# A change to a kernel

A Trainium2 kernel in raw Bass. Each change is traced through the code before it is run; then its result is given, and at the end why.

## The inputs

From the reference program:

~~~python
D_MODEL = 1024
BATCH = 1
SEQ = 512
DEPTH = 1
MEM_LEN = 256
MLA_HEADS = 8
QK_NOPE = 64
QK_ROPE = 32
V_HEAD = 64
Q_LORA = 256
KV_LORA = 256
ROPE_THETA = 10000.0
Q_BLOCK = 128
S5_GROUP_CH = 16
S5_WIDTH = 512
S5_GROUPS = S5_WIDTH // S5_GROUP_CH
S5_STATE = 64
DT_MIN = 1e-3
DT_MAX = 1e-1
XATTN_HEADS = 4
XATTN_HEAD_DIM = 128
N_EXPERTS = 64
TOP_K = 8
N_EXPERT_GROUPS = 8
TOPK_GROUPS = 4
EXPERT_FF = 256
SHARED_FF = 256
ROUTED_SCALE = 2.5
MOE_BLOCK = 128
LN_EPS = 1e-5
RMS_EPS = 1e-6
DEEPNORM_ALPHA = (2.0 * DEPTH) ** 0.25
DEEPNORM_BETA = (8.0 * DEPTH) ** -0.25
IN_SIZES = (Q_LORA, KV_LORA, QK_ROPE, S5_WIDTH, D_MODEL, D_MODEL)
IN_WIDTH = sum(IN_SIZES)
IN_OFFSETS = tuple(int(v) for v in np.cumsum(IN_SIZES)[:-1])
_first_inputs = first_inputs
_narrow_inputs = first_inputs
D_MIX = D_MODEL
D_A = D_MIX // 2
D_B = D_MIX - D_A
HEAD_DIM = 64
H_A = D_A // HEAD_DIM
H_B = D_B // HEAD_DIM
N_KV = 2
GQA = H_B // N_KV
D_KV = N_KV * HEAD_DIM
CHUNK = 128
N_GATES = 3
def setup_inputs(seed=0):
    out = dict(first_inputs(seed))
    for name, value in second_inputs(seed + 1).items():
        if name != "x":
            out[name + "_2"] = value
    return out
def setup_inputs(seed=0):
    import zlib
    import numpy as np
    out = dict(_drawn_inputs(seed))
    spreads = {}
    factors = {}
    for name, (base, spread) in spreads.items():
        noise = np.random.default_rng([zlib.crc32(name.encode()), seed]).standard_normal(out[name].shape)
        drawn = base * np.exp(spread * noise) if base else spread * noise
        out[name] = __import__('jax').numpy.asarray(drawn.astype(out[name].dtype))
    for name, factor in factors.items():
        out[name] = (out[name] * factor).astype(out[name].dtype)
    return out
~~~

## The kernel

This version passes the check below. Parts that the changes do not touch are left out, as marked.

~~~python
from contextlib import ExitStack
import numpy as np
import concourse.bass as bass
from concourse import mybir
F32 = mybir.dt.float32
I32 = mybir.dt.int32
U32 = mybir.dt.uint32
ALU = mybir.AluOpType
ACT = mybir.ActivationFunctionType
AX = mybir.AxisListType.X
P = 128
T = 512
NT = T // P
D = 1024
KD = D // P
NMEM = 256
H1, NOPE, ROPE = 8, 64, 32
# ... lines 18 to 27 left out
NW = 8
# ... lines 29 to 69 left out
OWN_BANKS = {"kc": (7,), "memT": (7,), "s5y": (7,), "s2": (0, 1, 2, 3), "pt2": (4, 5), "o2": (6, 7), "fd": (6, 7, 0, 2, 1, 3, 4, 5),
# ... lines 71 to 74 left out
        self.n, self.read, self.by, self.where, self.before = {}, {}, {}, {}, {}
# ... lines 76 to 108 left out
GM_LAST = GM_AT[max(GM_AT)]
def psum_order():
    o = []
    add = lambda name, i, by: o.append((name, i, by))
    def s5_in(i):
        add("s5r", i, "dve")
        add("s5i", i, "dve")
    def s5_out(i):
        if i % 4 == 3:
            add("s5y", i // 4, "dve")
    for i in range(4):
        add("u", i, "act")
    for t in range(NT):
        add("hqkv", t, "act")
        s5_in(t)
    s5_out(0)
    add("krope", 0, "dve")
    s5_out(1)
    add("gm", GM_FIRST, "act")
    for c in range(4):
        add("hT", c, "act")
    for h in range(H1):
        add("q", h, "dve")
        if h % 3 == 0:
            s5_in(4 + h // 3)
        if h % 3 == 1:
            s5_out(2 + h // 3)
    for c in range(4):
        add("kn", c, "act")
    for t in range(NT):
        add("v", t, "act")
    for h in range(H1 + 2):
# ... lines 141 to 150 stand in the diff
            for qt in range(NT):
                add("pt", 4 * (h - 1) + qt, "act" if qt % 2 else "dve")
        if h == H1:
            s5_in(15)
        if h <= H1:
            s5_out(5 + h)
    for m in range(KD):
        add("ym", m, "dve")
        if m in (1, 4):
            s5_out(14 + m // 4)
    for c in range(4):
        add("memT", c, "act")
    for i in range(8):
        add("mix", i, "dve")
    for h in range(XH):
        add("kx", h, "act")
    for t in range(2):
        add("vx", t, "act")
    for c in range(KD):
        add("x1T", c, "act" if c % 2 else "dve")
    for h in range(XH):
        add("xq", h, "act")
    for h in range(XH + 2):
        if h < XH:
            for qt in range(NT):
                add("xs", 4 * h + qt, "act")
        if h >= 2:
            add("xo", h - 2, "act")
        if 1 <= h <= XH:
            for qt in range(NT):
                add("xpt", 4 * (h - 1) + qt, "act" if qt % 2 else "dve")
    for i in range(8):
# ... lines 183 to 192 left out
    for i in range(8):
        add("sd", i, "dve")
    for t in range(NT):
        if t == 0:
            add("hT2", 0, "act")
            add("hT2", 1, "act")
        add("uv", 2 * t, "act")
        if t + 1 < NT:
            add("hT2", 2 * t + 2, "act")
            add("hT2", 2 * t + 3, "act")
        add("uv", 2 * t + 1, "act")
    for c in range(2):
        add("kc", c, "dve")
    for t in range(NT):
        add("vs", t, "act")
    for h in range(8):
        add("sv", h, "dve")
    for c in range(4):
        add("ck", c, "act")
    for c in range(4):
        add("aT", c, "act")
    add("kcc", 0, "act")
    add("vcc", 0, "act")
    for qt in range(NT):
        add("sc", qt, "dve")
    for i in range(8):
        add("woa", i, "dve")
    for qt in range(NT):
        add("pct", qt, "dve")
    for m in range(4):
        add("s2", m, "dve")
    for w in range(NW + 2):
# ... lines 225 to 239 stand in the diff
                add("s2", 8 * (w + 1) + m, "dve")
        if w >= 2 and w % 2 == 1:
            add("o2", (w - 3) // 2, "act")
        if 1 <= w <= NW:
            add("pt2", 5 * (w - 1) + 4, "act")
        if w + 1 < NW:
            for m in range(2, 4):
                add("s2", 8 * (w + 1) + m, "dve")
    add("sb", 0, "dve")
    for i in range(6):
        add("wob", i, "dve")
    for i in range(4):
        add("h4T", i, "act")
    for i in range(6, 8):
        add("wob", i, "dve")
    for i in range(4, 8):
        add("h4T", i, "act" if i % 2 else "dve")
    for p in DOWN_PARTS:
        for t in range(2):
            add("fd", 2 * DOWN_PARTS.index(p) + t, "act" if p == "p1" else "dve")
    return o
G_UNITS = 3 * KD // 2
Z_UNITS = 3
F0 = G_UNITS + Z_UNITS
SIGS = KD
def panel_plan():
    p = [("u", i, ("u", i)) for i in range(4)]
    p += [("hqkv", i, ("hqkv", 3)) for i in range(4)]
    p += [("krope", 0, ("krope", 0)), ("gm", GM_FIRST, ("gm", GM_FIRST))]
    p += [("q", i, ("q", 4 * i + 3)) for i in range(2)]
    p += [("kn", 0, ("kn", 3)), ("v", 0, ("v", 3))]
    p += [("gm", m, ("gm", m)) for m in GM_AT.values()]
# ... lines 272 to 275 left out
    p += [("mix", k, ("mix", 7)) for k in range(8)]
# ... lines 277 to 282 left out
    for what, c0, z in (("zq", 0, 0), ("kc", 0, None), ("zq", 2, 1), ("ksw", 0, 2), ("kc", 1, None)):
        p += [(what, c0, (what, c0))] if z is None else [(what, c0 + j, ("unit", G_UNITS + z)) for j in range(2)]
# ... lines 285 to 296 left out
def host_stream(w):
# ... lines 298 to 319 left out
    ks = np.concatenate([kr[:, half:], kr[:, :half]], 1)
    krope = np.concatenate([kr, kr, ks, ks], 1)
    qh = []
    for h in range(H1):
# ... lines 324 to 326 left out
    ukv = w_ukv.reshape(256, H1, 128)
# ... lines 328 to 332 left out
    c2 = {n: w2[:, off + 128 * j:off + 128 * (j + 1)] for j, n in enumerate(("kc", "vc", "ks", "vs", "kw", "vw"))}
# ... lines 334 to 340 left out
    make = {
# ... lines 342 to 346 left out
        "mix": lambda i: rows(w["w_out"][0], i, 0, D), "kx": lambda i: a_panel(w["w_xkv"][0], i * P),
# ... lines 348 to 350 left out
        "kc": lambda i: a_panel(c2[("kc", "vc")[i]], 0), "ksw": lambda i: a_panel(c2[("ks", "kw")[i]], 0),
# ... lines 352 to 439 left out
def build(nc, a, out, scratch):
    plan = Plan(psum_order(), 8)
    with ExitStack() as ctx:
# ... lines 443 to 446 left out
        bank = [ctx.enter_context(nc.psum_tensor(f"bank{i}", [P, 512], F32)) for i in range(8)]
        def tile(name, i):
            return bank[plan.where[name, i]]
# ... lines 450 to 469 left out
        def fm(slab, k, at=0):
            return slab[:, at + k * T:at + (k + 1) * T]
# ... lines 472 to 512 left out
        merged = slab2
        gm_home = {m: fm(slab9, 3) if m == GM_FIRST else fm(merged, m) for m in range(KD)}
# ... lines 515 to 623 left out
        READ = {p: i for i, p in enumerate(("p2", "p6", "p5 first", "p7", "p5", "p3", "p4"))}
# ... lines 625 to 661 left out
        def g_weights(n):
            q, kind = n // 3, n % 3
            if kind == 0:
                return [panel("gs", 2 * q + i)[:, 512 * j:512 * j + 512] for i in range(2) for j in range(2)]
            at = 512 * (kind - 1)
            return [panel("glu", 2 * q + i)[:, at + 256 * j:at + 256 * j + 256] for i in range(2) for j in range(2)]
# ... lines 668 to 699 left out
        dve_evac = sem("dve_evac")
# ... lines 701 to 712 left out
        merged_ready = sem("merged_ready")
# ... lines 714 to 738 left out
        unit_part, unit_kept, unit_read = sem("unit_part"), sem("unit_kept"), sem("unit_read")
# ... lines 740 to 752 left out
        def panel(what, i):
            n = panel_at[what, i]
            return ring[:, slot(n) * PW_:(slot(n) + 1) * PW_]
# ... lines 756 to 865 left out
        def _(pe):
            closed = [0]
            def free(name, i):
                key = plan.before[name, i]
                if key:
                    pe.wait_ge(act_evac if plan.by[key] == "act" else dve_evac, plan.done(*key))
            def close(mm, name, i):
                closed[0] += 1
                assert plan.full(name, i) == closed[0], (name, i, closed)
                mm.then_inc(psum_full, 1)
            def evac(name, i):
                pe.wait_ge(act_evac if plan.by[name, i] == "act" else dve_evac, plan.done(name, i))
            def need(what, i):
                n = panel_at[what, i]
                pe.wait_ge(landed[slot(n)], 16 * uses(n))
            def product(name, i, lhs, rhs, dst=None, new=True, last=True):
                if new:
                    free(name, i)
# ... lines 884 to 886 left out
                if last:
                    close(mm, name, i)
                return mm
            def turn(name, i, blocks, parts=P):
                free(name, i)
                for j, x in enumerate(blocks):
                    mm = nc.tensor.transpose(tile(name, i)[0:parts, j * P:(j + 1) * P], x, ident)
                close(mm, name, i)
            def mcols(what, i, kn, at=0):
                p = panel(what, i)
                return [p[:, (at + k) * P:(at + k + 1) * P] for k in range(kn)]
            def s5_in(i):
                r = slice(32 * (i % 4), 32 * (i % 4) + 32)
                for name, m in (("s5r", b_re), ("s5i", b_im)):
                    product(name, i, [m[r, i // 4, :]], [fm(uT, i // 4)[r, :]])
            def s5_out(i):
                if i % 4 == 0:
                    free("s5y", i // 4)
# ... lines 905 to 911 left out
                if i % 4 == 3:
                    close(nc.tensor.matmul(y[r, :], c_im[:, i, :], s5xi(i), start=False, stop=True), "s5y", i // 4)
            def nsa_scores(w, m):
                i, br, q, j = w // 2, w % 2, m // 2, m % 2
                r = slice(64 * j, 64 * j + 64)
                product("s2", 8 * w + m, [fm(q2T, i)[r, q * P:(q + 1) * P]], [(ksT, kwT)[br][r, 0:(q + 1) * P]],
                        tile("s2", 8 * w + m)[:, 0:(q + 1) * P])
            def nsa_turn(w, m):
                q = NEED_Q[m] - 1
                pe.wait_ge(scaled_dve, 6 * w + 2 * min(q, 2) + 2)
                if q == 3:
                    pe.wait_ge(scaled_pool, 2 * w + m - 2 if m >= 3 else 2 * w)
                turn("pt2", 5 * w + m, [nsa_p(w, j, q, k, k + 1) for j, q, k in nsa_blocks[4 * m:4 * m + 4]])
            def nsa_values(w):
# ... lines 926 to 929 left out
                if br == 0:
                    free("o2", i)
# ... lines 932 to 943 left out
                else:
                    close(mm, "o2", i)
            for i in range(4):
                need("u", i)
                free("u", i)
# ... lines 949 to 953 left out
                close(mm, "u", i)
            for t in range(NT):
                if t == 0:
                    for k in range(4):
                        need("hqkv", k)
                product("hqkv", t, [fm(xT, k)[:, t * P:(t + 1) * P] for k in range(KD)],
                        [panel("hqkv", k // 2)[:, (k % 2) * 512:(k % 2) * 512 + 512] for k in range(KD)])
# ... lines 961 to 964 left out
                s5_in(t)
            s5_out(0)
            need("krope", 0)
            product("krope", 0, mcols("krope", 0, KD), [fm(xT, k) for k in range(KD)])
            s5_out(1)
            def gm(m):
                need("gm", m)
                product("gm", m, mcols("gm", m, KD), [fm(xT, k) for k in range(KD)])
            gm(GM_FIRST)
            for c in range(4):
                pe.wait_ge(norm_ready, NORM["hq"] + 4)
                turn("hT", c, [hq[:, t, c * P:(c + 1) * P] for t in range(NT)])
            for h in range(H1):
                if h == 0:
                    evac("hT", 1)
                if h % 4 == 0:
                    need("q", h // 4)
                product("q", h, mcols("q", h // 4, 2, 2 * (h % 4)), [fm(hT, k) for k in range(2)])
                if h % 3 == 0:
                    s5_in(4 + h // 3)
                if h % 3 == 1:
                    s5_out(2 + h // 3)
            need("kn", 0)
            evac("hT", 3)
            for c in range(4):
                product("kn", c, mcols("kn", 0, 2, 2 * c), [fm(hT, 2 + k) for k in range(2)])
            need("v", 0)
            for t in range(NT):
                product("v", t, [fm(hT, 2 + k)[:, t * P:(t + 1) * P] for k in range(2)],
                        [panel("v", 0)[:, k * 512:(k + 1) * 512] for k in range(2)])
            for h in range(H1 + 2):
                if h < H1:
                    evac("q", h)
                    evac("kn", h // 2)
                    pe.wait_ge(khat_ready, h // 4 + 1)
                    for qt in range(NT):
                        free("s", 4 * h + qt)
                        dst = tile("s", 4 * h + qt)
# ... lines 1003 to 1008 stand in the diff
                    evac("pt", 4 * (h - 2) + 3)
                    evac("v", 3)
                    free("o", o)
                    for k in range(NT):
                        for g in (h - 3, h - 2):
                            r = slice(64 * (g % 2), 64 * (g % 2) + 64)
# ... lines 1015 to 1022 stand in the diff
                    g = h - 1
                    for qt in range(NT):
                        pe.wait_ge(probs_ready, 8 * g + 4 + qt + 1)
                        turn("pt", 4 * g + qt, [probs(g, qt)[:, k * P:(k + 1) * P] for k in range(qt + 1)])
                if h == H1:
                    s5_in(15)
                if h <= H1:
                    s5_out(5 + h)
            for m in range(KD):
                if m % 2 == 0:
                    need("ym", m // 2)
                if m == 0:
                    evac("o", 3)
                product("ym", m, mcols("ym", m // 2, 4, 4 * (m % 2)), [fm(oT, k) for k in range(4)])
                if m in (1, 4):
                    s5_out(14 + m // 4)
            def g_product(n, p, w, x, kn):
                i = PART[p]
                if n in (0, G_UNITS):
                    key = plan.last_before("memT" if n == 0 else "kc", i)
                    pe.wait_ge(act_evac if plan.by[key] == "act" else dve_evac, plan.done(*key))
                elif p == "p1":
                    pe.wait_ge(unit_kept, n)
                else:
                    pe.wait_ge(unit_read, 7 * (n - 1) + READ[p] + 1)
                for k in range(kn):
                    mm = nc.tensor.matmul(bank[i][:, 0:256], w[:, k * P:(k + 1) * P], x[:, k, :], start=(k == 0), stop=(k == kn - 1))
                mm.then_inc(unit_part, 1)
            def g_unit(n, kn, weights, at, blocks_, tb, t0):
                a11, a12, a21, a22 = weights
                h11, h12, h21, h22 = blocks_
                g_product(n, "p1", a11, h11, kn)
                g_product(n, "p2", a12, h21, kn)
                pe.wait_ge(sums_ready, 4 * n + 1)
                pe.wait_ge(t_ready, t0 + 1)
                g_product(n, "p5", at(1), tb[0], kn)
                pe.wait_ge(sums_ready, 4 * n + 2)
                pe.wait_ge(t_ready, t0 + 2)
                g_product(n, "p6", at(2), tb[1], kn)
                pe.wait_ge(sums_ready, 4 * n + 3)
                pe.wait_ge(t_ready, t0 + 3)
                g_product(n, "p7", at(3), tb[2], kn)
                pe.wait_ge(sums_ready, 4 * n + 4)
                g_product(n, "p3", at(4), h22, kn)
                pe.wait_ge(t_ready, t0 + 4)
                g_product(n, "p4", a22, tb[3], kn)
            for n in range(G_UNITS):
                q, kind = n // 3, n % 3
                if kind < 2:
                    for m in (2 * q, 2 * q + 1):
                        need(("gs", "glu")[kind], m)
                if n == 1:
                    pe.wait_ge(gelu_ready, 4)
                if kind == 0:
                    g_unit(n, 4, g_weights(n), lambda i: g_sums(n, i), xb, xt, 0)
                else:
                    g_unit(n, 2, g_weights(n), lambda i: g_sums(n, i), yb, yt, 4)
                if n >= G_UNITS - 4:
# ... lines 1081 to 1092 stand in the diff
                need("kx", h)
                if h == 0:
                    evac("memT", 3)
                product("kx", h, mcols("kx", h, KD), [memT[:, k * 256:(k + 1) * 256] for k in range(KD)],
                        tile("kx", h)[:, 0:256])
            for t in range(2):
                if t == 0:
                    for k in range(4):
                        need("vx", k)
                product("vx", t, [memT[:, k * 256 + t * P:k * 256 + (t + 1) * P] for k in range(KD)],
                        [panel("vx", k // 2)[:, (k % 2) * 512:(k % 2) * 512 + 512] for k in range(KD)])
            for c in range(KD):
                pe.wait_ge(norm_ready, NORM["ln1"] + 4)
                turn("x1T", c, [tm(x1, t)[:, c * P:(c + 1) * P] for t in range(NT)])
            for h in range(XH):
                need("xq", h)
                if h == 0:
                    evac("x1T", 6)
                    evac("x1T", 7)
                product("xq", h, mcols("xq", h, KD), [fm(x1T, k) for k in range(KD)])
            for h in range(XH + 2):
                if h < XH:
                    evac("xq", h)
                    evac("kx", h)
                    for qt in range(NT):
                        product("xs", 4 * h + qt, [fm(xqT, h)[:, qt * P:(qt + 1) * P]], [kxT[:, h, :]],
                                tile("xs", 4 * h + qt)[:, 0:256])
                if h >= 2:
                    g = h - 2
                    evac("xpt", 4 * g + 2)
                    evac("xpt", 4 * g + 3)
                    evac("vx", 1)
                    product("xo", g, [vx[:, k, g * P:(g + 1) * P] for k in range(2)],
                            [probsT(g)[:, k, :] for k in range(2)])
                if 1 <= h <= XH:
                    g = h - 1
                    for qt in range(NT):
                        pe.wait_ge(probs_ready, 8 * H1 + 4 * g + qt + 1)
                        turn("xpt", 4 * g + qt, [xprobs(g, qt)[:, k * P:(k + 1) * P] for k in range(2)])
            evac("xo", 3)
            for i in range(8):
                t, half = i // 2, i % 2
                if i == 0:
                    for k in range(4):
                        need("xa", k)
                product("xa", i, [fm(oxT, k)[:, t * P:(t + 1) * P] for k in range(4)],
                        [panel("xa", k)[:, half * 512:half * 512 + 512] for k in range(4)])
            for c in range(KD):
                if c == 0:
                    pe.wait_ge(norm_ready, NORM["ln2"] + 3)
                free("x2T", c)
# ... lines 1144 to 1146 left out
            for c in range(KD):
                close(nc.tensor.transpose(tile("x2T", c)[:, 3 * P:4 * P], tm(xhat, 3)[:, c * P:(c + 1) * P], ident), "x2T", c)
            pe.wait_ge(in_misc, 64)
            free("lgT", 0)
# ... lines 1151 to 1157 left out
            close(mm, "lgT", 0)
            evac("lgT", 0)
            free("lg", 0)
# ... lines 1161 to 1163 left out
            close(mm, "lg", 0)
            def places():
                pe.wait_ge(route_mask, 1)
                free("pos", 0)
# ... lines 1168 to 1174 left out
                close(mm, "pos", 0)
            pe.wait_ge(in_sd, 80)
            for c in range(2):
                for name in ("sg", "su"):
                    free(name, c)
# ... lines 1180 to 1184 left out
                    close(mm, name, c)
# ... lines 1186 to 1293 left out
            def shared_down(t):
                for half in range(2):
                    free("sd", 2 * t + half)
# ... lines 1297 to 1299 left out
            def add_slot(k, t):
                pe.wait_ge(*ygot(k, t))
                pe.wait_ge(diag_ready, t + 1 + 4 * (4, 5, 7).index(k))
                for half in range(2):
                    mm = nc.tensor.matmul(tile("sd", 2 * t + half)[:, :], diag[k][t], yslot[k][t][:, half * 512:half * 512 + 512],
                                          start=False, stop=(k == 7))
                    if k == 7:
                        close(mm, "sd", 2 * t + half)
# ... lines 1308 to 1319 left out
            for i in range(8):
                t, half = i // 2, i % 2
                if i == 0:
                    for k in range(KD):
                        need("uv", k)
                if half == 0:
                    evac("hT2", 2 * t + 1)
                product("uv", i, [fm(h2T, k)[:, t * P:(t + 1) * P] for k in range(KD)],
                        [panel("uv", k)[:, half * 512:half * 512 + 512] for k in range(KD)])
                if half == 0 and t + 1 < NT:
                    turn_tile(t + 1)
            for z, c in ((0, None), (None, 0), (1, None), (2, None), (None, 1)):
                if z is None:
                    need("kc", c)
                    product("kc", c, mcols("kc", c, KD), [fm(h2T, k) for k in range(KD)])
                else:
                    for n in z_panels(z):
                        pe.wait_ge(landed[slot(n)], 16 * uses(n))
                    g_unit(G_UNITS + z, 4, z_weights(z), lambda i: z_sums(z, i), zb, zt, 8)
            pe.wait_ge(unit_kept, F0)
            pe.wait_ge(unit_read, 7 * F0)
            for t in range(NT):
                if t == 0:
                    for k in range(4):
                        need("vs", k)
                product("vs", t, [fm(h2T, k)[:, t * P:(t + 1) * P] for k in range(KD)],
                        [panel("vs", k // 2)[:, (k % 2) * 512:(k % 2) * 512 + 280] for k in range(KD)],
# ... lines 1347 to 1352 left out
            for what, name, x, j0 in (("w1k", "ck", kcA, 0), ("w1v", "ck", vcA, 2)):
                for k in range(4):
                    need(what, k)
                for jt in range(2):
                    free(name, j0 + jt)
                    dst = tile(name, j0 + jt)
                    w1 = [panel(what, i // 4)[:, (i % 4) * 256 + jt * P:(i % 4) * 256 + jt * P + P] for i in range(16)]
# ... lines 1360 to 1362 left out
                    close(mm, name, j0 + jt)
# ... lines 1364 to 1368 left out
            free("kcc", 0)
# ... lines 1370 to 1373 left out
            close(mm, "kcc", 0)
            evac("ck", 3)
            free("vcc", 0)
            for j in range(2):
                for i in range(4):
                    for c in range(2):
                        mm = nc.tensor.matmul(tile("vcc", 0)[32 * i:32 * i + 32, 64 * j:64 * j + 64],
                                              h1v[:, c, 32 * j:32 * j + 32], cmpw2[:, 1, c, :], start=(c == 0), stop=(c == 1))
            close(mm, "vcc", 0)
            evac("kcc", 0)
            for qt in range(NT):
                free("sc", qt)
                dst = tile("sc", qt)[:, 0:256].rearrange("p (j i n) -> p j i n", j=2, i=4)
                for i in range(4):
                    mm = nc.tensor.matmul(dst[:, :, i, :], fm(q2T, i)[:, qt * P:(qt + 1) * P], kcT, start=True, stop=True)
                close(mm, "sc", qt)
            for k in range(4):
                need("woa", k)
            evac("aT", 3)
            for i in range(8):
                t, half = i // 2, i % 2
                product("woa", i, [fm(aT, k)[:, t * P:(t + 1) * P] for k in range(4)],
                        [panel("woa", k)[:, half * 512:half * 512 + 512] for k in range(4)])
            for qt in range(NT):
                pe.wait_ge(cmp_exp, NT + qt + 1)
                turn("pct", qt, [scs[:, qt, 4 * j:4 * j + 4, :].rearrange("p h n -> p (h n)") for j in range(2)])
            evac("vs", 3)
            pe.wait_ge(gate_ready, SIGS + KD + 2)
            evac("vcc", 0)
            evac("pct", 3)
            for m in range(4):
                nsa_scores(0, m)
            for w in range(NW + 2):
# ... lines 1407 to 1422 stand in the diff
                if w >= 2:
                    nsa_values(w - 2)
                if 1 <= w <= NW:
                    nsa_turn(w - 1, 4)
                if w + 1 < NW:
                    for m in range(2, 4):
                        nsa_scores(w + 1, m)
            evac("o2", 3)
            pe.wait_ge(squares_ready, 2)
            free("sb", 0)
            for t in range(NT):
                for c in (0, 3):
                    mm = nc.tensor.matmul(tile("sb", 0)[:, t:t + 1], bsq[:, c * T + t * P:c * T + (t + 1) * P],
                                          ones_f[:, 0:1], start=(c == 0), stop=(c == 3))
            close(mm, "sb", 0)
            def turn_half(a):
                pe.wait_ge(norm_ready, NORM["h4"] + 2 * a + 2)
                for i in range(4):
                    turn("h4T", 4 * a + i, [tm(h4, t)[:, c * P:(c + 1) * P] for c in (2 * i, 2 * i + 1) for t in (2 * a, 2 * a + 1)])
            for i in range(8):
                t, half = i // 2, i % 2
                if i == 0:
                    for k in range(4):
                        need("wob", k)
                product("wob", i, [fm(bT, k)[:, t * P:(t + 1) * P] for k in range(4)],
                        [panel("wob", k)[:, half * 512:half * 512 + 512] for k in range(4)])
                if i == 5:
                    turn_half(0)
            def unit_product(n, p, w, x):
                at = unit_at(n, p)
                if at >= 8:
                    old, was = UNIT_AT[at - 8]
                    if was == "p1":
                        pe.wait_ge(unit_kept, F0 + old + 1)
                    else:
                        pe.wait_ge(unit_read, 7 * F0 + read_at(old, was) + 1)
# ... lines 1459 to 1461 left out
            def unit_panels(n):
                return panel(("fg", "fu")[n % 2], 2 * (n // 2)), panel(("fg", "fu")[n % 2], 2 * (n // 2) + 1)
# ... lines 1464 to 1488 left out
            for n in range(2):
                name = ("fg", "fu")[n]
                need(name, 0)
                need(name, 1)
# ... lines 1493 to 1508 left out
            for n in range(2, UNITS):
                name, j = ("fg", "fu")[n % 2], n // 2
                need(name, 2 * j)
                need(name, 2 * j + 1)
                for p in ("p1", "p2", "p5", "p6", "p7", "p3", "p4"):
                    unit_step(n, p)
            def down_step(p, t, k, x, w):
                i = 2 * DOWN_PARTS.index(p) + t
                if k == 0:
                    free("fd", i)
                mm = nc.tensor.matmul(tile("fd", i)[:, :], x, w, start=(k == 0), stop=(k == KH - 1))
                if k == KH - 1:
                    close(mm, "fd", i)
                return mm
            def plain_steps(k):
                need("fd", 2 * k)
                w = panel("fd", 2 * k)
                for t in range(2):
                    if k == 0 and t == 0:
                        pe.wait_ge(unit_read, 7 * (F0 + UNITS) - 7)
# ... lines 1529 to 1531 left out
                if k == 0:
                    pe.wait_ge(unit_read, 7 * (F0 + UNITS) - 5)
                for t in range(2):
                    down_step("p2", t, k, a_block(0, 1, k, t), w[:, 512:1024])
            def sum_steps(k):
                if k == 0:
                    pe.wait_ge(unit_read, 7 * (F0 + UNITS))
# ... lines 1539 to 1553 left out
            for k in range(KH):
                for t in range(2):
                    down_step("p5", t, k, s1_at(k)[:, t * P:(t + 1) * P], t1_at(k))
                if k % 2 == 0:
                    need("fb", k // 2)
                for t in range(2):
                    down_step("p3", t, k, s4_at(k)[:, t * P:(t + 1) * P],
                              panel("fb", k // 2)[:, 512 * (k % 2):512 * (k % 2) + 512])
# ... lines 1562 to 1566 left out
        def _(act):
# ... lines 1568 to 1591 left out
            def exp(name, n, m, dst, width, freed):
                act.wait_ge(max_ready, H1 + m - 4 * H1 + 1)
# ... lines 1594 to 1653 left out
            for h in range(H1 + 2):
                if h <= H1:
                    s5_tables(7 + h)
                if h < H1:
# ... lines 1658 to 1667 left out
                if 1 <= h <= H1:
# ... lines 1669 to 1676 left out
                if h < H1:
# ... lines 1678 to 1684 left out
            for m in range(KD):
                nc.scalar.activation(fm(merged, m), gm_home[m], ACT.Sigmoid).then_inc(gate_ready, 1)
# ... lines 1687 to 1697 left out
            for n in range(G_UNITS):
                act.wait_ge(unit_part, 7 * n + 1)
                if n >= 2:
                    act.wait_ge(unit_read, 7 * n - 7)
                nc.scalar.activation(g_kept(n, 0), bank[PART["p1"]][:, 0:256], ACT.Copy).then_inc(unit_kept, 1)
                if n % 3 < 2:
                    act.wait_ge(unit_read, 7 * n + 7)
                    x = g_out(n)
                    nc.scalar.activation(x, x, ACT.Sigmoid).then_inc(gate_ready, 1)
                if n >= G_UNITS - 4:
                    c = n - (G_UNITS - 4)
# ... lines 1709 to 1877 left out
            for z in range(Z_UNITS):
                n = G_UNITS + z
                act.wait_ge(unit_part, 7 * n + 1)
                if z == 2:
                    act.wait_ge(unit_read, 7 * n - 7)
                nc.scalar.activation(z_kept(z, 0), bank[PART["p1"]][:, 0:256], ACT.Copy).then_inc(unit_kept, 1)
                if z < 2:
                    act.wait_ge(unit_read, 7 * n + 7)
# ... lines 1886 to 1894 left out
                dst = (h1k, h1v)[c // 2][:, c % 2, :].rearrange("p (j n) -> p j n", j=2)[:, :, 0:NC_]
                nc.scalar.activation(dst, tile("ck", c)[:, 0:62].rearrange("p (j n) -> p j n", j=2),
                                     ACT.Gelu_apprx_tanh).then_inc(act_evac, 1)
            act.wait_ge(dve_evac, plan.done("sv", 7))
            for c in range(4):
                copy("aT", c, fm(aT, c), tile("aT", c)[:, :], col("out_a", c))
            full("kcc", 0)
            for j in range(2):
                r = slice(64 * j, 64 * j + 64)
                i = nc.scalar.activation(kcT[r, j, 0:NC_], tile("kcc", 0)[r, 0:NC_], ACT.Copy)
            i.then_inc(act_evac, 1)
            copy("vcc", 0, vcR, tile("vcc", 0)[:, 0:128].rearrange("p (j n) -> p j n", j=2))
            for qt in range(NT):
                act.wait_ge(cmp_exp, qt + 1)
                nc.scalar.activation(scs[:, qt, :, 0:NC_], scs[:, qt, :, 0:NC_], ACT.Exp).then_inc(act_ready, 1)
            for t in range(NT):
                nc.scalar.activation(vg[:, t, :], ug[:, t, :], ACT.Square,
                                     accum_out=sumsq[:, 4 + t:5 + t]).then_inc(sumsq_ready, 1)
            def nsa_exp(w, m):
                q, j = m // 2, m % 2
                at = 8 * (w % 2) + m
                act.wait_ge(dve_evac, plan.done("s2", 8 * w + m))
                x = nsa_p(w, j, q)
                nc.scalar.activation(x, x, ACT.Exp, scale=-1.0, bias=nsa_min[:, at:at + 1],
                                     accum_out=nsa_sum[:, at:at + 1]).then_inc(exp_ready, 1)
            def nsa_turned(w, m):
                full("pt2", 5 * w + m)
                if w >= 2:
                    if w % 2 == 0:
                        act.wait_ge(values_done, w // 2)
                    else:
                        full("o2", (w - 2) // 2)
# ... lines 1927 to 1939 stand in the diff
                    for m in range(6, 8):
                        nsa_exp(w, m)
                if w >= 2 and w % 2 == 1:
                    i = (w - 3) // 2
                    full("o2", i)
                    nc.scalar.activation(fm(bsq, i), tile("o2", i)[:, :], ACT.Square).then_inc(bsq_ready, 1)
                    nc.scalar.activation(fm(bT, i), tile("o2", i)[:, :], ACT.Copy, scale=col("out_b", i)).then_inc(act_evac, 1)
                if 1 <= w <= NW:
                    nsa_turned(w - 1, 4)
            def half_turned(i):
                full("h4T", i)
                for j in range(2):
                    c = 2 * (i % 4) + j
                    ins = nc.scalar.activation(fm(h4T, c)[:, 256 * (i // 4):256 * (i // 4) + 256], tile("h4T", i)[:, 256 * j:256 * j + 256],
                                               ACT.Copy, scale=col("norm_ffn", c))
                ins.then_inc(act_evac, 1)
            for i in range(4):
                half_turned(i)
            for n in range(2):
                act.wait_ge(unit_part, 7 * F0 + unit_at(n, "p1") + 1)
                nc.scalar.activation(kept(n, 0), unit_bank(n, "p1"), ACT.Copy).then_inc(unit_kept, 1)
            for i in (5, 7):
                half_turned(i)
            for n in range(1, UNITS):
                if n >= 2:
                    act.wait_ge(unit_part, 7 * (F0 + n) + 1)
                    act.wait_ge(unit_read, max(7 * (F0 + n) - 7, 7 * F0 + 14))
                    nc.scalar.activation(kept(n, 0), unit_bank(n, "p1"), ACT.Copy).then_inc(unit_kept, 1)
                if n % 2 == 1:
                    act.wait_ge(unit_read, 7 * (F0 + n) if n > 1 else 7 * F0 + 13)
                    x = unit_out(n - 1)
                    nc.scalar.activation(x, x, ACT.Silu).then_inc(gate_ready, 1)
# ... lines 1972 to 1974 left out
        def _(dve):
# ... lines 1976 to 1985 left out
            def ts(out_, in_, s1, s2, op0, op1=ALU.bypass):
                return nc.vector.tensor_scalar(out_, in_, s1, s2, op0, op1)
# ... lines 1988 to 2131 left out
            for h in range(H1):
# ... lines 2133 to 2159 left out
            dve.wait_ge(dve_evac, plan.done("q", H1 - 1))
# ... lines 2161 to 2169 left out
            for h in range(H1 + 2):
                if h < H1:
                    for qt in range(NT):
                        masked_max(h, qt)
                if h < H1:
# ... lines 2175 to 2177 left out
                if 1 <= h <= H1:
# ... lines 2179 to 2181 left out
                if h == H1:
# ... lines 2183 to 2185 left out
            for m in range(KD):
                full("ym", m)
                dve.wait_ge(gate_ready, m + 1)
                tt(fm(merged, m), tile("ym", m)[:, :], fm(merged, m), ALU.mult).then_inc(dve_evac, 1)
# ... lines 2190 to 2193 left out
            def add_parts(n, x, kept_at, bank_of):
                p1, u2, u3, u4 = [kept_at(i) for i in range(4)]
                def add(dst, p, y, part=None):
                    dve.wait_ge(unit_part, 7 * n + PART[p] + 1)
                    if part:
                        dve.wait_ge(unit_read, 7 * n + part)
                    tt(dst, bank_of(p), y, ALU.add).then_inc(unit_read, 1)
# ... lines 2201 to 2236 left out
            for n in range(G_UNITS):
                q, kind = n // 3, n % 3
                if kind == 0:
                    dve.wait_ge(act_evac, plan.done("gm", GM_LAST))
                    if q > 0:
                        dve.wait_ge(merged_ready, 2 * q)
                add_parts(n, g_out(n), lambda i: g_kept(n, i), lambda p: bank[PART[p]][:, 0:256])
                if n + 2 < G_UNITS:
                    g_weight_sums(n + 2)
                if kind == 2:
# ... lines 2247 to 2249 left out
                    dve.wait_ge(unit_read, 7 * n + 7)
                    link(tt(v, v, a, ALU.mult))
                    x = merged[:, 1024 * q:1024 * q + 1024]
                    tt(x, x, v, ALU.add).then_inc(merged_ready, 2)
# ... lines 2254 to 2270 left out
            for t in residual("mix", x1, xtok):
# ... lines 2272 to 2537 left out
            def z_weight_sums(z, between=()):
                for n in z_panels(z):
                    dve.wait_ge(landed[slot(n)], 16 * uses(n))
                if z == 2:
                    dve.wait_ge(unit_part, 7 * G_UNITS + 7)
                four_sums(G_UNITS + z, lambda i: z_sums(z, i), *z_weights(z), between=between)
# ... lines 2544 to 2546 left out
            for z in range(Z_UNITS):
                add_parts(G_UNITS + z, z_out[z], lambda i: z_kept(z, i), lambda p: bank[PART[p]][:, 0:256])
# ... lines 2549 to 2552 left out
            dve.wait_ge(unit_read, 7 * F0)
# ... lines 2554 to 2600 left out
            def nsa_mask(w, m):
                q, j = m // 2, m % 2
                at = 8 * (w % 2) + m
                if w >= 2 and m % 2 == 0:
                    full("pt2", 5 * (w - 2) + (0, 1, 3, 4)[q])
                full("s2", 8 * w + m)
                width = (q + 1) * P
                nc.vector.tensor_tensor_reduce(nsa_p(w, j, q), tile("s2", 8 * w + m)[:, 0:width], mask4[:, 4 * P - width:4 * P],
                                               -1.0, 3.0e38, ALU.add, ALU.min, nsa_min[:, at:at + 1]).then_inc(dve_evac, 1)
            def nsa_factor(w, half):
                at = 8 * (w % 2) + 4 * half
                i, br = w // 2, w % 2
                dve.wait_ge(exp_ready, 8 * w + 4 * half + 4)
                link(nc.vector.reciprocal(nsa_inv[:, at:at + 4], nsa_sum[:, at:at + 4]))
                g = gates[:, 2 * half:2 * half + 2, 8 * (1 + br) + i:8 * (1 + br) + i + 5:4]
                v = lambda x: x[:, at:at + 4].rearrange("p (q j) -> p q j", j=2)
                return tt(v(nsa_fac), v(nsa_inv), g, ALU.mult)
            def nsa_scale(w, m):
                at = 8 * (w % 2) + m
                x = nsa_p(w, m % 2, m // 2)
                ts(x, x, nsa_fac[:, at:at + 1], None, ALU.mult).then_inc(scaled_dve, 1)
            def nsa_turned(w, m):
                full("pt2", 5 * w + m)
                if w >= 2:
                    if w % 2 == 0:
                        dve.wait_ge(values_done, w // 2)
                    else:
                        full("o2", (w - 2) // 2)
                nc.vector.tensor_copy(nsa_pT(w, 512 * m, 512 * m + 512), tile("pt2", 5 * w + m)[:, :]).then_inc(dve_evac, 1)
            dve.wait_ge(mask_ready, 1)
            for w in range(NW + 1):
                if w < NW:
                    for m in range(4):
                        nsa_mask(w, m)
                if w >= 1:
                    nsa_factor(w - 1, 1).then_inc(fac_ready, 1)
                    dve.wait_ge(fac_ready, w)
                    for m in range(4, 6):
# ... lines 2639 to 2651 stand in the diff
            full("sb", 0)
            nc.vector.tensor_copy(sumsq[:, 0:4], tile("sb", 0)[:, 0:4]).then_inc(dve_evac, 1)
            dve.wait_ge(dve_evac, plan.done("sb", 0))
            def weight_sums(n, between=()):
                name, j = ("fg", "fu")[n % 2], n // 2
                for m in (2 * j, 2 * j + 1):
                    at = panel_at[name, m]
                    dve.wait_ge(landed[slot(at)], 16 * uses(at))
                if n >= 2:
                    dve.wait_ge(unit_part, 7 * (F0 + n - 2) + 7 if n > 3 else 7 * F0 + 14)
                wa, wb = panel(name, 2 * j), panel(name, 2 * j + 1)
                four_sums(F0 + n, lambda i: sums(n, i), wa[:, 0:512], wa[:, 512:1024], wb[:, 0:512], wb[:, 512:1024], between)
            def h4_scale(t):
                r, n = pending[t]
                dve.wait_ge(rstd_ready, n)
                ts(tm(h4, t), tm(x4, t), r, None, ALU.mult).then_inc(norm_ready, 1)
            rb, n = root(sumsq[:, 0:4], 1.0 / 512, 1e-6)
            dve.wait_ge(rstd_ready, n)
            for t in range(NT):
                for half in range(2):
                    i = 2 * t + half
                    full("wob", i)
                    x = tm(x4, t)[:, half * 512:half * 512 + 512]
                    stt(x, tile("wob", i)[:, :], rb[:, t:t + 1], x, ALU.mult, ALU.add).then_inc(dve_evac, 1)
                dve.wait_ge(dve_evac, plan.done("wob", 2 * t + 1))
                ask_rms(tm(x4, t), t)
                if t >= 1:
                    h4_scale(t - 1)
                if t in (0, 2):
                    weight_sums(t // 2)
            h4_scale(3)
            for i in (4, 6):
# ... lines 2684 to 2692 left out
            def first_units():
                def add(n, dst, p, y, part=None):
                    dve.wait_ge(unit_part, 7 * F0 + unit_at(n, p) + 1)
                    if part:
                        dve.wait_ge(unit_read, 7 * F0 + read_at(n, part) + 1)
                    tt(dst, unit_bank(n, p), y, ALU.add).then_inc(unit_read, 1)
# ... lines 2699 to 2713 left out
            for n in range(UNITS):
# ... lines 2715 to 2720 left out
                if n % 2 == 1:
                    dve.wait_ge(unit_read, 7 * (F0 + n) + 7)
# ... lines 2723 to 2727 left out
            dve.wait_ge(unit_read, 7 * (F0 + UNITS))
            dve.wait_ge(actf_ready, KH)
            def down_sums(k):
# ... lines 2731 to 2735 left out
                left, right = panel("fd", 2 * k), panel("fd", 2 * k + 1)
# ... lines 2737 to 2761 left out
            for t in range(2):
# ... lines 2763 to 2767 left out
                tt(x, x, p1_kept[t], ALU.add).then_inc(unit_read, 1)
            for t in range(2):
# ... lines 2770 to 2772 left out
                tt(x, x, u2_kept[t], ALU.add).then_inc(unit_read, 1)
            for t in range(2):
                tt(u3_kept[t], part("p7", t), u2_kept[t], ALU.add).then_inc(dve_evac, 1)
                read("p7", t)
                for j in range(2):
                    x = x_block(1, j, t)
                    tt(x, x, u3_kept[t], ALU.add).then_inc(unit_read, 1)
            dve.wait_ge(unit_read, 7 * (F0 + UNITS) + 8)
# ... lines 2781 to 2808 left out
        def _(pool):
# ... lines 2810 to 2949 left out
            for w in range(NW):
# ... lines 2951 to 3008 left out
~~~

## The check

Each version is built for the chip and then run in the instruction-level simulator with its race detector on. The run must end, and the outputs must be finite and agree with the reference within bounds. A version can fail by a data race, a semaphore race, a deadlock, NaN or inf, wrong values, a read of memory that it has not written, or a refusal by the build. The simulator fills memory that was never written with NaN and refuses most reads of bytes that still belong to an earlier tile.

## Change 1, to the kernel above

~~~diff
--- before.py
+++ after.py
@@ -141,10 +141,10 @@
         if h < H1:
             for qt in range(NT):
                 add("s", 4 * h + qt, "dve")
+        if h < H1:
+            s5_in(7 + h)
         if h >= 3 and h % 2 == 1:
             add("o", (h - 3) // 2, "act")
-        if h < H1:
-            s5_in(7 + h)
         if h in GM_AT:
             add("gm", GM_AT[h], "act")
         if 1 <= h <= H1:
@@ -225,15 +225,11 @@
         if 1 <= w <= NW:
             add("pt2", 5 * (w - 1), "dve")
         if w < NW:
-            for m in range(4, 6):
+            for m in range(4, 8):
                 add("s2", 8 * w + m, "dve")
         if 1 <= w <= NW:
             add("pt2", 5 * (w - 1) + 1, "act")
             add("pt2", 5 * (w - 1) + 2, "dve")
-        if w < NW:
-            for m in range(6, 8):
-                add("s2", 8 * w + m, "dve")
-        if 1 <= w <= NW:
             add("pt2", 5 * (w - 1) + 3, "act")
         if w + 1 < NW:
             for m in range(2):
@@ -1003,6 +999,8 @@
                         mm = nc.tensor.matmul(dst[:, 0:(qt + 1) * P], fm(qhat, h)[:, qt * P:(qt + 1) * P],
                                               fm(khat, h)[:, 0:(qt + 1) * P], start=True, stop=True)
                         close(mm, "s", 4 * h + qt)
+                if h < H1:
+                    s5_in(7 + h)
                 if h >= 3 and h % 2 == 1:
                     o = (h - 3) // 2
                     evac("pt", 4 * (h - 2) + 2)
@@ -1015,8 +1013,6 @@
                             mm = nc.tensor.matmul(tile("o", o)[r, k * P:T], v_tok[:, k, 64 * g:64 * g + 64],
                                                   probsT(g)[:, k, k * P:T], start=(k == 0), stop=(k == NT - 1))
                     close(mm, "o", o)
-                if h < H1:
-                    s5_in(7 + h)
                 if h in GM_AT:
                     gm(GM_AT[h])
                 if 1 <= h <= H1:
@@ -1081,12 +1077,23 @@
                     c = n - (G_UNITS - 4)
                     pe.wait_ge(norm_ready, NORM["mem"] + 2)
                     turn("memT", c, [memtok[t][:, (2 * c + j) * P:(2 * c + j + 1) * P] for j in range(2) for t in range(2)])
-            pe.wait_ge(merged_ready, KD)
-            for i in range(8):
+            for k in range(KD):
+                need("mix", k)
+            pe.wait_ge(unit_read, 7 * G_UNITS)
+            pe.wait_ge(merged_ready, KD - 2)
+            for ks in (range(KD - 2), range(KD - 2, KD)):
+                if ks[0] > 0:
+                    pe.wait_ge(merged_ready, KD)
+                for i in range(2):
+                    if ks[0] == 0:
+                        free("mix", i)
+                    for k in ks:
+                        mm = nc.tensor.matmul(tile("mix", i)[:, :], fm(merged, k)[:, 0:P],
+                                              panel("mix", k)[:, i * 512:i * 512 + 512], start=(k == 0), stop=(k == KD - 1))
+                    if ks[0] > 0:
+                        close(mm, "mix", i)
+            for i in range(2, 8):
                 t, half = i // 2, i % 2
-                if i == 0:
-                    for k in range(KD):
-                        need("mix", k)
                 product("mix", i, [fm(merged, k)[:, t * P:(t + 1) * P] for k in range(KD)],
                         [panel("mix", k)[:, half * 512:half * 512 + 512] for k in range(KD)])
             for h in range(XH):
@@ -1407,16 +1414,11 @@
                 if 1 <= w <= NW:
                     nsa_turn(w - 1, 0)
                 if w < NW:
-                    for m in range(4, 6):
+                    for m in range(4, 8):
                         nsa_scores(w, m)
                 if 1 <= w <= NW:
-                    for m in range(1, 3):
+                    for m in range(1, 4):
                         nsa_turn(w - 1, m)
-                if w < NW:
-                    for m in range(6, 8):
-                        nsa_scores(w, m)
-                if 1 <= w <= NW:
-                    nsa_turn(w - 1, 3)
                 if w + 1 < NW:
                     for m in range(2):
                         nsa_scores(w + 1, m)
@@ -1927,13 +1929,12 @@
                 nc.scalar.activation(nsa_pT(w, 512 * m, 512 * m + 512), tile("pt2", 5 * w + m)[:, :], ACT.Copy).then_inc(act_evac, 1)
             for w in range(NW + 2):
                 if w < NW:
-                    for m in range(4):
+                    for m in range(5):
                         nsa_exp(w, m)
                 if 1 <= w <= NW:
                     nsa_turned(w - 1, 1)
                 if w < NW:
-                    for m in range(4, 6):
-                        nsa_exp(w, m)
+                    nsa_exp(w, 5)
                 if 1 <= w <= NW:
                     nsa_turned(w - 1, 3)
                 if w < NW:
@@ -2639,13 +2640,11 @@
                         nsa_scale(w - 1, m)
                     nsa_turned(w - 1, 0)
                 if w < NW:
-                    for m in range(4, 6):
+                    for m in range(4, 8):
                         nsa_mask(w, m)
                 if w >= 1:
                     nsa_turned(w - 1, 2)
                 if w < NW:
-                    for m in range(6, 8):
-                        nsa_mask(w, m)
                     link(nsa_factor(w, 0))
                     for m in range(4):
                         nsa_scale(w, m)
~~~

### Trace

**Step 1. Hunks in order.**
- psum_order, heads: `s5_in(7 + h)` (s5r, s5i, dve) moves ahead of `add("o", ...)`.
- psum_order, NSA: s2 8w+6 and 8w+7 move ahead of pt2 +1 and +2.
- PE, heads: `s5_in(7 + h)` moves ahead of the o product and its `evac("pt", ...)`.
- PE, mix: `merged_ready` KD becomes `unit_read` 7*G_UNITS, then `merged_ready` KD-2; mix 0 and 1 run k=0..5, then k=6,7 after KD.
- PE, NSA: scores 4..7 together, then turns 1..3.
- ACT, NSA: `nsa_exp` m=4 moves ahead of `nsa_turned(w-1, 1)`.
- DVE, NSA: masks 6,7 move ahead of `nsa_turned(w-1, 2)`.

**Step 2. Does PE close in plan order around the heads?** Plan for h=3: s 12..15, s5r/s5i 10, o 0, gm if any, pt 8..11. PE: scores, `s5_in(7 + h)`, o, gm, turns of g=2. They agree, so `assert plan.full(name, i) == closed[0]` holds here. At h=8 and h=9 both `if h < H1` guards are false; `s5_in(15)` stays after pt.

Per-evacuator order: s5 is dve and o is act, so the swap leaves both sequences alone and every `plan.done` keeps its rank.

**Step 3. Can the earlier s5_in deadlock?** `product` calls `free("s5r", ...)`, whose wait depends on the bank the Plan gives; the allocator is left out. For even h, and for h=1, the passing code already ran s5_in straight after the scores with no o between. For odd h>=3, s5_in formerly followed `evac("pt", 4 * (h - 2) + 3)`; now it precedes it. An older occupant would be a score of this h (DVE's `masked_max`, first in its trip), a pt of g<=h-2, or an earlier o. ACT has its pt work under `if 1 <= h <= H1`, so pt of g=h-2 belongs to its trip h-1, which needs nothing of s5_in(7+h). No cycle appears in the printed lines. Operands: uT and b_re/b_im are the ones used by s5_in from the hqkv loop on.

**Step 4. mix: which merged bytes are read after KD-2?** DVE at kind 2: `x = merged[:, 1024 * q:1024 * q + 1024]`, `.then_inc(merged_ready, 2)`. q=0,1,2 bring it to 6 = KD-2. fm(merged, k) is columns 512k..512k+511, so q covers k=2q and 2q+1; k=0..5 ends at column 3071, and q=3 starts at 3072. The first pass touches only finished columns. Increments come from one engine in order, so 6 can only mean q=0..2. The second pass waits for 8 before k=6,7.

**Step 5. Are the unit banks free?** Units write `bank[PART[p]]` outside the Plan, and the old KD wait covered the last unit. Now `pe.wait_ge(unit_read, 7 * G_UNITS)` = 84 covers unit 11. Each unit gives seven increments by DVE (READ lists seven), so 84 means every DVE bank read of units 0..11 is complete.

p1 is different: ACT reads it, with `unit_kept`. Could ACT still be reading the p1 bank of unit 11? `add_parts` takes p1 as `kept_at(0)`, and its adds take a kept value as y. The body that awaits `unit_kept` is left out. The old wait was also a DVE signal, and DVE's `dve.wait_ge(unit_read, 7 * n + 7)` precedes the merged add, with no ACT p1 read in between. So the cover through DVE is the same chain: the kept copy must exist before the adds that use it, and they are among the seven.

memT in bank 7 is a Plan tile, so `free("mix", i)` handles it if mix 0 or 1 falls there.

**Step 6. Two open groups.** Mix 0 and 1 stay open together. On the PSUM page of the Trainium skill, a `first_mm` clears bits over its whole bank on the quadrants written, so these two open groups, which both start and both write all the quadrants, must not share a bank. Both free waits come before either closes, and a shared bank would make mix 1 wait for mix 0's evacuation. Mix is not in the printed OWN_BANKS text; consecutive tiles of an eight-bank Plan should differ, but that allocator is unseen. Within a group start is k==0 only and stop is k==7 only; only matmuls of the other of the two groups fall between, so with separate banks the sum is complete. Shapes: lhsT [128,128], moving [128,512], out one 2 KiB bank; t=0 and half=i match i=0,1 of the old formula. Closes: mix 0, mix 1, then 2..7, as in the plan.

**Step 7. Panels and progress.** `need("mix", k)` for all eight precedes the matmuls. Their release is `("mix", 7)`, still the last close. PE's wait for 84 needs only parts PE has issued, ACT's p1 copies and DVE's adds. DVE then finishes q=3 without mix. No cycle.

**Step 8. NSA: PE against plan.** Trip w=1: pt2 0; s2 12..15; pt2 1,2,3; s2 16,17; pt2 4; s2 18,19. PE: turn(0,0), scores(1,4..7), turns 1..3, scores(2,0..1), values skipped, turn 4, scores(2,2..3). Equal. At w=0, s2 4..7 then 8..11. At w=8, only pt2 35..39 and values; equal.

Evacuation order. DVE for w: masks 0..3, pt2 +0, masks 4..7, pt2 +2; plan's dve order is the same. ACT: pt2 +1, +3, o2, +4; also the same.

**Step 9. NSA: cycle?** s2 has banks 0..3, pt2 banks 4,5. Take w=3.
- turn(2,0) needs w=2 scales, and the bank of pt2 8, copied by ACT in trip 2.
- Scores(3,4..7) need masks (3,0..3), which are first in DVE's trip.
- DVE: factor(2,1) needs exp_ready 24, from ACT's trip 2; scales; turned(2,0); masks 4..7, whose s2 fulls precede turn 1 on PE.
- ACT: exp(3,4) needs mask(3,4), which needs nothing from turned(2,1). Then turned(2,1).
- turn(2,3) needs pt2 11 copied by ACT: reached. It also waits for scaled_pool, which hangs on fac_ready, set before mask(3,4); the Pool loop is left out.
- turned(2,2) on DVE needs turn(2,2), whose bank is freed by turned(2,0): done. turn(2,4) needs turned(2,2): done.
- scores(4,0..1) need masks (3,4..5): done.

At w=0 the turned calls are skipped and factor(0,0) awaits exps 0..3, which precede exp 4. At w=8 no scores, masks or exps remain. It drains.

**Step 10. NSA: overwritten buffers?** Masks 6,7 of w write nsa_p and nsa_min of parity w%2. `full("pt2", 5 * (w - 2) + (0, 1, 3, 4)[q])` at m=6 awaits turn(w-2,4), issued on PE in trip w-1, so it is met and follows the exps and pool scaling of w-2. Exp(w,4) overwrites nsa_sum column 4 of its parity; its reader factor(w-2,1) ran in DVE trip w-1, followed by the semaphore-waited scaling and mask(w,4), which exp awaits. exp_ready still counts m=0..7 in order, so `8 * w + 4` still means m=0..3.

**Step 11. Weighing.** No certain fault was found. What remains unseen is the Plan's bank choice for s5r and mix, the left-out body of `add_parts`, and the Pool loop. The riskiest new access is the mix 0/1 matmul over banks and merged columns before the last unit's final add; `pe.wait_ge(unit_read, 7 * G_UNITS)` with `pe.wait_ge(merged_ready, KD - 2)` closes it. The forecast is a pass.

Verdict before the run: it passes the check (chance of passing: 88 in 100).

### Result

The version passed the check.

## Why change 1 passed

A near version failed with a data race:

~~~text
PsumBankConflict: PSUM bank conflict (core 0): PE WRITE(bank1) and the earlier DVE READ(bank1) both use PSUM bank 1, partitions 0-31, and nothing orders them: the earlier instruction is DVE instruction #507 and engine PE is only synchronized with DVE instructions through #506.
Prior Instruction I-8100 : DVE TensorTensor wait:S[unit_part]>=79 out=[dt.float32@work_set+2048:[[6656, 128], [1, 256]]] in=[dt.float32@bank1_set:[[512, 128], [1, 256]], dt.float32@s5x_set+3744:[[5120, 128], [1, 256]]] op=AluOpType.add  update:S[unit_read]++1
[cut]
~~~

From that version to this one:

~~~diff
--- before.py
+++ after.py
@@ -1080,4 +1080,5 @@
             for k in range(KD):
                 need("mix", k)
+            pe.wait_ge(unit_read, 7 * G_UNITS)
             pe.wait_ge(merged_ready, KD - 2)
             for ks in (range(KD - 2), range(KD - 2, KD)):
~~~

The riskiest place is the start of `mix` 0 and 1, issued after only `merged_ready` KD-2 = 6, which covers q = 0 to 2. At that value DVE may still be reading the banks of the last unit, n = 11.

`pe.wait_ge(unit_read, 7 * G_UNITS)` holds PE until 84, that is, until all seven counted DVE adds of each of the 12 units are complete.

The near version lacks just this line. Its message names a DVE add with `wait:S[unit_part]>=79`; by `7 * n + PART[p] + 1` that is n = 11 with PART 1, reading bank1. It ends with `S[unit_read]++1`, so the 84 count includes it. PE's write of bank1 (likely an early `mix` matmul; the printed message cuts it off) was ordered only through #506, one short of #507.

The earlier kernel's `pe.wait_ge(merged_ready, KD)` gave this order indirectly: DVE makes the q = 3 increment only after `dve.wait_ge(unit_read, 7 * n + 7)`, 84 for n = 11.

The deciding rule is in the PSUM page of the Trainium skill and in the message: two engines must not use one bank and quadrant at once. The operands are safe too, since k = 6, 7 wait for `merged_ready` KD.

The trace in hindsight. The forecast was right. Step 5 decided it: 84 covers every counted DVE bank read of units 0 to 11. Step 4 closed the other half, the columns below 3072.



Step 5's chain for ACT's p1 read rests on the left-out body of `add_parts`, and step 6's separate banks for `mix` 0 and 1 on the left-out allocator. Steps 3 and 9 lean on the allocator and on the left-out Pool loop.

The pass settles these doubts for the simulator: no deadlock, conflict or wrong sum arose from them. A chip run was not run.

To carry over. When a wait on a final count is lowered so that a consumer starts early, list what the old count also implied, such as finished reads of PSUM banks that are about to be rewritten, and check that an explicit wait now covers each.
